# A change to a kernel

A Trainium2 kernel in Tile. Each change is traced through the code before it is run; then its result is given, and at the end why.

## The inputs

From the reference program:

~~~python
D_MODEL = 1024
BATCH = 1
SEQ = 512
DEPTH = 2
GRID_W = 64
CTX_LEN = 256
EPS = 1e-6
RET_HEADS = 4
RET_DK = 64
RET_DV = 128
RET_CHUNK = 128
RET_DECAY_EXP = (5.0, 7.0, 9.0, 11.0)
RET_ROPE_BASE = 10000.0
POOL_GROUPS = 4
POOL_GW = 128
POOL_WINDOWS = (2, 4, 8, 16)
ATT_HEADS = 8
ATT_KV_HEADS = 2
ATT_HD = 64
ATT_WINDOW = 128
ATT_BLOCK = 128
ROPE_BASE = 10000.0
MLP_HIDDEN = 4 * D_MODEL
N_BRANCH = 3
RET_QK_W = RET_HEADS * RET_DK
RET_V_W = RET_HEADS * RET_DV
ATT_Q_W = ATT_HEADS * ATT_HD
ATT_KV_W = ATT_KV_HEADS * ATT_HD
POOL_W = POOL_GROUPS * POOL_GW
CTX_SIDE_SIZES = (RET_QK_W, RET_V_W, ATT_KV_W, ATT_KV_W)
QUERY_SIDE_SIZES = (RET_QK_W, RET_V_W, ATT_Q_W, POOL_W, N_BRANCH * D_MODEL)
IN_SIZES = CTX_SIDE_SIZES + QUERY_SIDE_SIZES
CTX_SIDE_COLS = sum(CTX_SIDE_SIZES)
IN_COLS = sum(IN_SIZES)
kernel_name = 'hybrid_retention_pool_swa_dit_block'
F32 = jnp.float32
_drawn_inputs = setup_inputs
def setup_inputs(seed: int = 0) -> dict:
    key = jax.random.key(seed)
    ks = jax.random.split(key, 21)
    def nrm(k, shape, fan_in):
        return jax.random.normal(k, shape, F32) * fan_in ** -0.5
    def near_one(k, shape):
        return 1.0 + 0.02 * jax.random.normal(k, shape, F32)
    return {
        'x': jax.random.normal(ks[0], (BATCH, SEQ, D_MODEL), F32),
        'c': jax.random.normal(ks[1], (BATCH, D_MODEL), F32),
        'ctx': jax.random.normal(ks[2], (BATCH, CTX_LEN, D_MODEL), F32),
        'c_ctx': jax.random.normal(ks[3], (D_MODEL,), F32),
        'norm1_w': near_one(ks[4], (DEPTH, D_MODEL)),
        'norm2_w': near_one(ks[5], (DEPTH, D_MODEL)),
        'ada_w': nrm(ks[6], (DEPTH, D_MODEL, 6 * D_MODEL), D_MODEL),
        'ada_b': 0.02 * jax.random.normal(ks[7], (DEPTH, 6 * D_MODEL), F32),
        'w_in': nrm(ks[8], (DEPTH, D_MODEL, IN_COLS), D_MODEL),
        'ret_decay': jnp.asarray(RET_DECAY_EXP, F32)[None, None, :]
                     + 0.1 * jax.random.normal(ks[9], (DEPTH, 2, RET_HEADS), F32),
        'pool_w': nrm(ks[10], (DEPTH, POOL_GROUPS, POOL_GW, POOL_GW), POOL_GW),
        'pool_scale': near_one(ks[11], (DEPTH, POOL_W)),
        'q_norm_w': near_one(ks[12], (DEPTH, ATT_HD)),
        'k_norm_w': near_one(ks[13], (DEPTH, ATT_HD)),
        'attn_sink': 0.5 * jax.random.normal(ks[14], (DEPTH, ATT_HEADS), F32),
        'w_ret_out': nrm(ks[15], (DEPTH, RET_V_W, D_MODEL), RET_V_W),
        'w_pool_out': nrm(ks[16], (DEPTH, POOL_W, D_MODEL), POOL_W),
        'w_attn_out': nrm(ks[17], (DEPTH, ATT_Q_W, D_MODEL), ATT_Q_W),
        'w_out': nrm(ks[18], (DEPTH, D_MODEL, D_MODEL), D_MODEL),
        'w_mlp1': nrm(ks[19], (DEPTH, D_MODEL, MLP_HIDDEN), D_MODEL),
        'w_mlp2': nrm(ks[20], (DEPTH, MLP_HIDDEN, D_MODEL), MLP_HIDDEN),
    }
def setup_inputs(seed=0):
    import zlib
    import numpy as np
    out = dict(_drawn_inputs(seed))
    spreads = {}
    factors = {'norm1_w': 3.853,
     'pool_scale': 7.291,
     'q_norm_w': 8.0,
     'k_norm_w': 8.0,
     'attn_sink': 8.0,
     'norm2_w': 8.0}
    for name, (base, spread) in spreads.items():
        noise = np.random.default_rng([zlib.crc32(name.encode()), seed]).standard_normal(out[name].shape)
        drawn = base * np.exp(spread * noise) if base else spread * noise
        out[name] = __import__('jax').numpy.asarray(drawn.astype(out[name].dtype))
    for name, factor in factors.items():
        out[name] = (out[name] * factor).astype(out[name].dtype)
    return out
~~~

## The kernel

This version passes the check below. Parts that the changes do not touch are left out, as marked.

~~~python
import math
from collections import deque
from contextlib import ExitStack
import concourse.bass as bass
import concourse.tile as tile
from concourse import mybir
from concourse._compat import with_exitstack
F32 = mybir.dt.float32
F32R = mybir.dt.float32r
I32 = mybir.dt.int32
AF = mybir.ActivationFunctionType
ALU = mybir.AluOpType
AX = mybir.AxisListType
PSUM = bass.MemoryType.PSUM
P = 128
DM = 1024
KT = DM // P
SEQ = 512
NCTX = 256
TOK = SEQ + NCTX
NLT = SEQ // P
NT = TOK // P
DEPTH = 2
EPS = 1e-6
HID = 4096
# ... lines 26 to 31 stand in the diff
for _n, _w in (("ident", 128), ("mask", 640), ("rcos", 128), ("rsin", 128), ("idx", 4), ("recl", 32), ("recr", 32),
               ("relp", 128), ("reln", 128), ("mge", 128), ("mle", 128), ("acos", 256), ("asin", 256)):
    if _n == "relp":
        NKEEP = _o
    CST[_n] = (_o, _w)
    _o += _w
NCST = _o
@with_exitstack
def kernel_body(
    ctx: ExitStack,
    tc: tile.TileContext,
    x: bass.AP,
    c: bass.AP,
    cx: bass.AP,
    c_ctx: bass.AP,
# ... lines 47 to 62 left out
    w_mlp2: bass.AP,
    cst: bass.AP,
    out: bass.AP,
):
    nc = tc.nc
    V, A, T = nc.vector, nc.scalar, nc.tensor
    const = ctx.enter_context(tc.tile_pool(name="const", bufs=1))
    big = ctx.enter_context(tc.tile_pool(name="big", bufs=11))
    wp = ctx.enter_context(tc.tile_pool(name="wp", bufs=3))
    def bigt(name, dt=F32):
        return big.tile([P, 4, TOK], dt, name=name, tag="big")
    def flat(t):
        return t.rearrange("p a b -> p (a b)")
    class Weights:
        def __init__(self):
            self.plan = []
            self.raw = {}
            self.sp = {}
            self.bg = deque()
# ... lines 82 to 99 stand in the diff
                i = self.ns
# ... lines 101 to 114 stand in the diff
                    half = key[0] == "out" or key[0] in ("m1", "m2") and key[1] == 0
# ... lines 116 to 121 stand in the diff
        def tick(self):
            if self.bg:
# ... lines 124 to 130 stand in the diff
            self.dma(i + 3)
            self.split(i + 2)
            self.i += 1
            k, n = src.shape[1], src.shape[2]
            return tuple(t[:, : k * n].rearrange("p (k n) -> p k n", k=k) for t in self.sp.pop(i))
    W = Weights()
    def wslab(w, r0, nk, c0, n):
        return w[r0 : r0 + nk * P, c0 : c0 + n].rearrange("(k p) n -> p k n", p=P)
    G2 = (4, 6)
    T1 = ((C_RK, C_RV), (C_RV + 256, C_RQ))
    T2 = ((C_RG, C_RG + 256, C_AK, C_AQ, C_AQ + 256, 0, 1, 2, 3), (C_RG, C_RG + 256, C_AK, 3, 2, C_AQ, C_AQ + 256, 1, 0))
    PAIRS = ((0, 1), (2, 3), (4, 5))
    MJ = (2, 3)
    MG = ((((0, 256), (256, 256)), ((512, 256),)), (((0, 256),), ((256, 256),)))
    NG = (((0, 1, 2, 3), (4, 5)), ((0, 1), (2, 3)))
    def bslab(l, b, ft):
        w = (w_ret_out, w_pool_out, w_attn_out)[b][l][:, ft * P : (ft + 1) * P]
        if b < 2:
            return w.rearrange("(k p) n -> p k n", p=P)
        v = w.rearrange("(s g d) n -> s d g n", s=2, d=64)
        return (v[0], v[1])
    def t1_kper(l, pr):
        return 2 if l == 0 and pr == T1[0] else 4
    def tslots(l, key, cb, kh):
        W.add((key, l, cb, kh), wslab(w_in[l], kh * 512, 4, cb, 256))
# ... lines 156 to 161 stand in the diff
            if 0 < ch < 7:
                o.append(("m2", ch - 1, mlp2_groups(l, ch - 1)[0]))
        if l == 0:
            o += [("m2", 6, g) for g in NG[0]]
        else:
            o.append(("m2", 6, mlp2_groups(l, 6)[0]))
        return o
    for l in range(DEPTH):
        for pr in T1:
            kp = t1_kper(l, pr)
            for s in range(KT // kp):
                for cb in pr:
                    W.add(("t", l, cb, s), wslab(w_in[l], s * kp * P, kp, cb, 256))
        for cb in T2[l]:
            if cb < 4:
                W.add(("pu", l, cb), wslab(w_in[l], 0, 8, C_PU + cb * P, P))
            else:
                for kh in range(2):
                    tslots(l, "t", cb, kh)
        for b in range(3):
            for ft in range(G2[l] if b == 2 else 0):
                W.add(("gate", l, b, ft), wslab(w_in[l], 0, 8, C_GT + b * DM + ft * P, P))
            for ft in range(KT):
                if b < 2 or ft >= G2[l]:
                    W.add(("gate", l, b, ft), wslab(w_in[l], 0, 8, C_GT + b * DM + ft * P, P))
                W.add(("br", l, b, ft), bslab(l, b, ft))
        for gr in NG[l]:
            for cb in range(2):
# ... lines 190 to 196 stand in the diff
                for cb in range(2):
                    for kq in range(4 if o[1] == 6 else 2):
                        W.add(("m2", l, o[1], o[2], cb, kq), wslab(w_mlp2[l], o[1] * CHUNK + kq * 256, 2, cb * 512, 512))
    ident = const.tile([P, P], F32, name="ident")
    K = const.tile([P, NKEEP - P], F32, name="K")
    def C(n):
        o, w = CST[n]
        return K[:, o - P : o - P + w]
    sel = const.tile([P, 33], F32, name="sel")
    lgs = const.tile([P, DEPTH, 8], F32, name="lgs")
    cT = const.tile([P, KT, 32], F32, name="cT")
    cols = [const.tile([P, 4, KT, 2], F32, name=f"cols{l}") for l in range(DEPTH)]
    wcol = [const.tile([P, 68], F32, name=f"wcol{l}") for l in range(DEPTH)]
    Dm = const.tile([P, 4, P], F32, name="Dm")
# ... lines 211 to 219 left out
    grow = [tc.dram_tile([2, 2, DM], F32, name=f"grow{l}") for l in range(DEPTH)]
    xs = tc.dram_tile([SEQ, DM], F32, name="xs")
    def rsqrt(dst, v, n, pool):
        t = pool.tile([P, 8 if n <= 8 else 48], F32, name="rsq_t", tag="rsq_t" if n <= 8 else "rsq_T")[:, :n]
        vh = pool.tile([P, 8 if n <= 8 else 48], F32, name="rsq_v", tag="rsq_v" if n <= 8 else "rsq_V")[:, :n]
        V.tensor_scalar(out=dst.bitcast(I32), in0=v.bitcast(I32), scalar1=1, scalar2=None, op0=ALU.logical_shift_right)
        V.tensor_scalar(out=dst.bitcast(I32), in0=dst.bitcast(I32), scalar1=-1.0, scalar2=float(0x5F3759DF), op0=ALU.mult, op1=ALU.add)
        V.tensor_scalar(out=vh, in0=v, scalar1=-0.5, scalar2=None, op0=ALU.mult)
        for _ in range(3):
            V.tensor_tensor(out=t, in0=dst, in1=dst, op=ALU.mult)
            V.tensor_tensor(out=t, in0=t, in1=vh, op=ALU.mult)
            V.scalar_tensor_tensor(out=dst, in0=t, scalar=1.5, in1=dst, op0=ALU.add, op1=ALU.mult)
    def mm3(ps, ah, al, bh, bl, first, last, **kw):
        T.matmul(ps, ah, bh, start=first, stop=False, **kw)
        T.matmul(ps, ah, bl, start=False, stop=False, **kw)
        T.matmul(ps, al, bh, start=False, stop=last, **kw)
    lda = [None]
    E0, E1 = {(3, 0): V, (4, 0): V, (5, 0): V}, A
    def ada_dve(l, v, c0, wk, eng1):
        at = wk.tile([P, DM], F32, name=f"acc{l}{v}{c0}", tag="xn" if l else "jk", bufs=2 if l else 1)
        acc = [at[:, 0:512], at[:, 512:DM]]
        if eng1 is A:
            tm = wk.tile([P, DM], F32, name=f"acm{l}{v}{c0}", tag="xn", bufs=2)
        for s, (rv, ins) in enumerate(ada_load(l, v, c0, 512, nc.gpsimd)):
            lda[0] = getattr(ins, "ins", ins)
            for k in range(4):
                kk = 4 * s + k
                for st, eng in ((0, V), (1, eng1)):
                    w = cT[:, kk, st : st + 1]
                    if eng is A:
                        h = tm[:, 512 * (kk % 2) : 512 * (kk % 2) + 512] if kk else acc[st]
                        A.activation(out=h, in_=rv[:, k, :], func=AF.Copy, scale=w)
                        if kk:
                            nc.gpsimd.tensor_tensor(out=acc[st], in0=acc[st], in1=h, op=ALU.add)
                    elif kk == 0:
                        eng.tensor_scalar(out=acc[st], in0=rv[:, k, :], scalar1=w, scalar2=None, op0=ALU.mult)
                    else:
                        eng.scalar_tensor_tensor(out=acc[st], in0=rv[:, k, :], scalar=w, in1=acc[st], op0=ALU.mult, op1=ALU.add)
            yield None
        return acc
    def ada_load(l, v, c0, n, eng):
        kp = 2048 // n
        for s in range(KT // kp):
            rw = big.tile([P, 6, 512], F32, name=f"adaw{l}{v}{c0}{s}", tag="big")
            rv = rw.rearrange("p a b -> p (a b)")[:, : kp * n].rearrange("p (k n) -> p k n", k=kp)
            yield rv, eng.dma_start(out=rv, in_=wslab(ada_w[l], s * kp * P, kp, v * DM + c0, n))
    def ada(l, v, c0, n, ps_pool, ps_tag, wk, loads=None, eng1=None):
# ... lines 267 to 269 left out
        acc = None
        if eng1 is not None:
            g = ada_dve(l, v, c0, wk, eng1)
            while acc is None:
                try:
                    next(g)
                    yield 1.0
                except StopIteration as e:
                    acc = e.value
        pa = ps_pool.tile([P, 512], F32, name=f"ada{l}{v}{c0}", tag=ps_tag)
        for st in range(2 if acc else 0):
            for g in range(G):
                T.matmul(pa[32 * g : 32 * g + 32, :P], sel[:, 1 - st : 33 - st], acc[st][:, P * g : P * g + P],
                         start=(st == 0), stop=(st == 1 and not gate), skip_group_check=True, tile_position=(0, 32 * g))
        for s, (rv, ins) in enumerate(() if acc else loads or ada_load(l, v, c0, n, nc.gpsimd)):
            lda[0] = getattr(ins, "ins", ins)
            for k in range(kp):
                for g in range(G):
                    T.matmul(pa[32 * g : 32 * g + 32, :P], cT[:, kp * s + k, :], rv[:, k, P * g : P * g + P],
                             start=(s + k == 0), stop=(kp * s + k == KT - 1 and not gate), skip_group_check=True, tile_position=(0, 32 * g))
            yield 1.0
        row = wk.tile([P, P], F32, name=f"adar{l}{v}{c0}", tag="rt", bufs=2)
        if gate:
            for g in range(G):
                o = 16 + 8 * v + c0 // P + g
                T.matmul(pa[32 * g : 32 * g + 32, :P], wcol[l][:, o : o + 1].to_broadcast([P, 32]), ident, start=False, stop=True,
                         skip_group_check=True, tile_position=(0, 32 * g))
# ... lines 297 to 300 left out
        else:
            V.tensor_copy(row[: 32 * G], pa[: 32 * G, :P])
            vi = {0: 0, 1: 1, 3: 2, 4: 3}[v]
            ks = slice(c0 // P, c0 // P + G)
            pt = ps_pool.tile([P, 512], F32, name=f"adat{l}{v}{c0}", tag=ps_tag)
            T.transpose(pt[:, : 32 * G], row[: 32 * G], ident[: 32 * G, : 32 * G])
            dst = cols[l][:, vi, ks, :]
            src = pt[:, : 32 * G].rearrange("p (g q) -> p g q", g=G)[:, :, 0:2]
            bias = wcol[l][:, 16 + 8 * v : 24 + 8 * v][:, ks]
            V.tensor_tensor(out=dst, in0=src, in1=bias.unsqueeze(2).to_broadcast([P, G, 2]), op=ALU.add)
            if v in (1, 4):
                nw = (wcol[l][:, 0:8] if v == 1 else wcol[l][:, 8:16])[:, ks]
                V.scalar_tensor_tensor(out=dst, in0=dst, scalar=1.0, in1=nw.unsqueeze(2).to_broadcast([P, G, 2]), op0=ALU.add, op1=ALU.mult)
        yield 0.5
    def load_rows(l, wk, eng):
        rows = wk.tile([68, P], F32, name=f"lrows{l}", tag="rt", bufs=2)
        for src, r in ((norm1_w, 0), (norm2_w, 8), (ada_b, 16), (pool_scale, 64)):
            n = src.shape[1] // P
            eng.dma_start(out=rows[r : r + n, :], in_=src[l].rearrange("(k p) -> k p", p=P))
# ... lines 320 to 324 left out
    def log_gammas(wk):
        n = DEPTH * 8
        dec, z, u, um, eq = (wk.tile([P, n], F32, name=nm, tag=nm) for nm in ("dec", "z", "u", "um", "eq"))
        lg = lgs.rearrange("p l h -> p (l h)")
        nc.sync.dma_start(out=dec, in_=ret_decay.rearrange("l a b -> (l a b)").partition_broadcast(P))
        A.activation(out=z, in_=dec, func=AF.Exp, scale=-math.log(2.0))
        V.tensor_scalar(out=u, in0=z, scalar1=-1.0, scalar2=1.0, op0=ALU.mult, op1=ALU.add)
        A.activation(out=lg, in_=u, func=AF.Ln)
        V.tensor_scalar(out=um, in0=u, scalar1=1.0, scalar2=-1.0, op0=ALU.subtract, op1=ALU.mult)
        V.tensor_scalar(out=eq, in0=um, scalar1=0.0, scalar2=None, op0=ALU.is_equal)
        V.tensor_tensor(out=um, in0=um, in1=eq, op=ALU.add)
        V.reciprocal(out=um, in_=um)
        V.tensor_tensor(out=um, in0=um, in1=z, op=ALU.mult)
        V.tensor_tensor(out=lg, in0=lg, in1=um, op=ALU.mult)
        V.scalar_tensor_tensor(out=eq, in0=eq, scalar=-1.0, in1=z, op0=ALU.mult, op1=ALU.mult)
        V.tensor_tensor(out=lg, in0=lg, in1=eq, op=ALU.add)
    def mixer_consts(l, wk):
        K2 = wk.tile([P, NCST - NKEEP], F32, name=f"K2{l}", tag="K2", bufs=1)
# ... lines 343 to 349 left out
        V.tensor_scalar(out=nsink, in0=sinkb, scalar1=-1.0, scalar2=None, op0=ALU.mult)
        lg = lgs[:, l, :]
        for h in range(4):
            for d in range(2):
                col = lg[:, 4 * d + h : 4 * d + h + 1]
                A.activation(out=zeta[:, h, d : d + 1], in_=C("idx")[:, d : d + 1], func=AF.Exp, scale=col)
                A.activation(out=xi[:, h, d : d + 1], in_=C("idx")[:, 2 + d : 3 + d], func=AF.Exp, scale=col)
                et = wk.tile([P, P], F32, name=f"et{l}{h}{d}", tag="et")
                A.activation(out=et, in_=C("reln" if d else "relp"), func=AF.Exp, scale=col)
# ... lines 359 to 363 left out
        V.tensor_scalar(out=zeta, in0=zeta, scalar1=0.125, scalar2=None, op0=ALU.mult)
        for d in range(2):
            r = slice(64 * d, 64 * d + 64)
            A.activation(out=gC[r, :], in_=lg[r, 4 * d : 4 * d + 4], func=AF.Exp, scale=128.0)
# ... lines 368 to 371 left out
    def t_multi(specs, xh, xl, nk, kper, n, psp, tag):
        per = 512 // n
        banks = {}
        for s in range(nk // kper):
            for ci, (key, tiles, evict) in enumerate(specs):
                wh, wl = W.next(key + (s,))
                for ti, t in enumerate(tiles):
                    if s == 0 and ti % per == 0:
                        banks[ci, ti // per] = psp.tile([P, 512], F32, name=f"tg{t}", tag=tag)
                    bk = banks[ci, ti // per]
                    ps = bk[:, (ti % per) * n : (ti % per + 1) * n]
# ... lines 383 to 393 left out
    class Banks:
        def __init__(self, es, nm, **tags):
            self.p = {k: es.enter_context(tc.tile_pool(name=f"{nm}_{k}", bufs=b, space=PSUM, reuse_waits="tile")) for k, b in tags.items()}
        def tile(self, shape, dt, name, tag, bufs=None):
            return self.p[tag].tile(shape, dt, name=name, tag=tag)
# ... lines 399 to 421 left out
    def layer(l, u_in):
        last = l == DEPTH - 1
        tiles = list(range(NLT)) if last else list(range(NT))
# ... lines 425 to 428 left out
        ps = Banks(es, f"psn{l}", g=6, r=2)
        wk = es.enter_context(tc.tile_pool(name=f"wk_n{l}", bufs=1, reuse_waits="tile"))
# ... lines 431 to 436 left out
        if l == 0:
# ... lines 438 to 441 left out
            xr_in = [big.tile([P, 3, DM], F32, name=f"x0{q}", tag="big") for q in range(2)]
            xv = [xr_in[t // 3][:, t % 3, :] for t in range(NT)]
# ... lines 444 to 506 left out
        def rope_ret(dst):
            cosb = C("rcos").rearrange("p (t d) -> p t d", t=4)
            sinb = C("rsin").rearrange("p (t d) -> p t d", t=4)
            for t in range(0, 4, 2):
                ta = wk.tile([P, 2, 8, 32], F32, name=f"ra{t}", tag="sq")
                tb = wk.tile([P, 2, 8, 32], F32, name=f"rb{t}", tag="Pt")
                src = dst[:, t : t + 2, :].rearrange("p t (g d) -> p t g d", d=32)
                cb = cosb[:, t : t + 2, :].unsqueeze(2).to_broadcast([P, 2, 8, 32])
# ... lines 515 to 532 left out
        ps = Banks(es, f"psr{l}", g=3, r=5)
        esv = ExitStack()
        wkv = esv.enter_context(tc.tile_pool(name=f"wk_v{l}", bufs=1, reuse_waits="tile"))
        wk = es.enter_context(tc.tile_pool(name=f"wk_r{l}", bufs=1, reuse_waits="tile"))
# ... lines 537 to 544 left out
        def pool_gen(*gs):
            for g in gs:
                wh, wl = W.next(("pu", l, g))
# ... lines 548 to 569 left out
                for s in range(g + 1):
                    st = 1 if s == 0 else 1 << (s - 1)
                    dst = wk.tile([P, 800], F32, name=f"ps{g}{s}", tag=f"pls{s % 2}")
# ... lines 573 to 595 left out
        def ret_gen():
# ... lines 597 to 607 left out
            for i, t in enumerate(CHF):
# ... lines 609 to 614 left out
                if i < 5:
# ... lines 616 to 618 left out
                    else:
                        for h in range(4):
                            hs = slice(h * P, (h + 1) * P)
# ... lines 622 to 627 left out
            for t, pv in ((4, 3), (3, 2), (2, 1), (1, 0)):
                for h in range(4):
                    hs = slice(h * P, (h + 1) * P)
# ... lines 631 to 634 left out
            order = tiles if last else [4, 5, 0, 1, 2, 3]
            st = {}
# ... lines 637 to 664 left out
            def s_y(t):
# ... lines 666 to 670 left out
                sq = wk.tile([P, 4, P], F32, name=f"sq{t}", tag="sq")
# ... lines 672 to 678 left out
                th = wk.tile([P, 512], F32, name=f"thr{t}", tag="sq")
                A.activation(out=th, in_=rg[:, t, :], func=AF.Tanh, scale=0.5)
                V.scalar_tensor_tensor(out=th, in0=th, scalar=1.0, in1=rg[:, t, :], op0=ALU.add, op1=ALU.mult)
                for h in range(4):
                    hs = slice(h * P, (h + 1) * P)
# ... lines 684 to 700 left out
        def head_sums(src, nh, ss, tg):
            n = len(src.shape)
            sq = wk.tile([P, 512], F32, name="sqn", tag=tg, bufs=1)[:, : nh * 64].rearrange("p (h d) -> p h d", d=64)
# ... lines 704 to 711 left out
        def head_rope(src, rs, s, t, tg, eng=V):
# ... lines 713 to 768 left out
        hl = {}
# ... lines 770 to 813 left out
        ps = Banks(es, f"psa{l}", g=3, s=1, m1=2, m2=1)
        wkt = es.enter_context(tc.tile_pool(name=f"wk_t{l}", bufs=2, reuse_waits="tile"))
        wk = es.enter_context(tc.tile_pool(name=f"wk_a{l}", bufs=2, reuse_waits="tile"))
# ... lines 817 to 822 left out
        def to_hilo_att(nm):
            bh, bl = bigt(f"{nm}h{l}", F32R), bigt(f"{nm}l{l}", F32R)
            for t in tiles:
                sl = slice(t * P, (t + 1) * P)
                src = aq[:, t, :].rearrange("p (g i) -> p g i", g=4)
                A.activation(out=bh[:, :, sl], in_=src, func=AF.Copy)
                V.tensor_tensor(out=bl[:, :, sl], in0=src, in1=bh[:, :, sl].bitcast(F32), op=ALU.subtract)
            return bh, bl
        y = [bigt(f"y{l}{q}") for q in range(2)]
        def gate(b, ft, ths):
            gh, gl = W.next(("gate", l, b, ft))
            for (t0, n), th in zip(groups, ths):
                pg = ps.tile([P, 512], F32, name=f"pg{ft}{t0}", tag="g")
                for k in range(KT):
                    mm3(pg[:, :n], gh[:, k, :], gl[:, k, :], xh(k)[:, t0 : t0 + n], xl(k)[:, t0 : t0 + n], k == 0, k == KT - 1)
                    if k % 4 == 3:
                        W.tick()
                        yield 4 * 3 * n / 2400.0
                A.activation(out=th, in_=pg[:, :n], func=AF.Tanh, scale=0.5)
        th2 = []
        def gate2_gen():
            th2.append(flat(bigt(f"th2{l}"))[:, : G2[l] * ntok].rearrange("p (a n) -> p a n", n=ntok))
            for ft in range(G2[l]):
                yield from gate(2, ft, [th2[0][:, ft, t0 : t0 + n] for t0, n in groups])
        def branch_gen(b, mk):
            bh = bl = None
            for ft in range(KT):
                if b == 2 and ft < G2[l]:
                    ths = [th2[0][:, ft, t0 : t0 + n] for t0, n in groups]
                else:
                    ths = [wkt.tile([P, 512], F32, name=f"th{ft}{t0}", tag="th")[:, :n] for t0, n in groups]
                    yield from gate(b, ft, ths)
                if bh is None:
                    bh, bl = mk()
                if b == 2 and ft % 4 == 0:
                    yh[ft // 4] = bigt(f"yh{l}{ft // 4}", F32R)
                    yl[ft // 4] = bigt(f"yl{l}{ft // 4}", F32R)
                ph, pl = W.next(("br", l, b, ft))
                for (t0, n), th in zip(groups, ths):
                    pb = ps.tile([P, 512], F32, name=f"pb{ft}{t0}", tag="g")
                    for k in range(4):
                        mm3(pb[:, :n], ph[:, k, :], pl[:, k, :], bh[:, k, t0 : t0 + n], bl[:, k, t0 : t0 + n], k == 0, k == 3)
                    ysl = y[ft // 4][:, ft % 4, t0 : t0 + n]
                    if b == 0:
                        V.scalar_tensor_tensor(out=ysl, in0=th, scalar=1.0, in1=pb[:, :n], op0=ALU.add, op1=ALU.mult)
                    else:
                        V.scalar_tensor_tensor(out=th, in0=th, scalar=1.0, in1=pb[:, :n], op0=ALU.add, op1=ALU.mult)
                        V.tensor_tensor(out=ysl, in0=ysl, in1=th, op=ALU.add)
                    if b == 2:
                        hs = yh[ft // 4][:, ft % 4, t0 : t0 + n]
                        ls = yl[ft // 4][:, ft % 4, t0 : t0 + n]
                        A.activation(out=hs, in_=ysl, func=AF.Copy, scale=0.5)
                        V.scalar_tensor_tensor(out=ls, in0=ysl, scalar=0.5, in1=hs.bitcast(F32), op0=ALU.mult, op1=ALU.subtract)
                    W.tick()
                    yield 4 * 3 * n / 2400.0
        def att_gen():
            units = []
            for n in qtiles:
                if n >= NLT:
                    blks = [4, 5]
                else:
                    blks = ([n - 1] if n > 0 else []) + [n, 4, 5] + ([n + 1] if n < NLT - 1 else [])
                for p in range(4):
                    units.append((n, p, blks))
            st = {}
            qn = {}
            def prep_q(n, e):
                pt = ps.tile([P, 2, P], F32, name=f"pq{n}{e}", tag="m1")
                for p in range(2):
                    T.transpose(pt[:, p, :], aq[:, n, (2 * e + p) * P : (2 * e + p + 1) * P], ident)
                QS = [wk.tile([P, 2, P], F32R, name=f"QS{n}{e}{v}", tag=f"QS{e}{v}", bufs=1) for v in range(2)]
                for v in range(2):
                    r, o = KV[v], KV[1 - v]
                    A.activation(out=QS[v][r], in_=pt[r], func=AF.Copy)
                    V.tensor_tensor(out=QS[v][o], in0=pt[r], in1=QS[v][r].bitcast(F32), op=ALU.subtract)
                qn[n, e] = QS
            def sA(u):
# ... lines 900 to 903 left out
                nm = wk.tile([P, 2], F32, name=f"nm{n}{p}", tag="nm")
                sm = wk.tile([P, 2], F32, name=f"sm{n}{p}", tag="sm")
                Es = []
                for v in range(2):
                    S = ps.tile([P, 1024], F32, name=f"S{n}{p}{v}", tag="s")
                    runs = []
                    for i, b in enumerate(blks):
                        if runs and blks[i - 1] == b - 1 and b != 4 and (runs[-1][0] * P) // 512 == (i * P) // 512:
                            runs[-1][2] += 1
                        else:
                            runs.append([i, b, 1])
                    for bank in range(2):
                        rs_ = [r for r in runs if (r[0] * P) // 512 == bank]
                        mms = [(r, h) for h in range(2) for r in rs_]
                        for q, ((i, b, m), h) in enumerate(mms):
                            ks = slice(b * P, (b + m) * P)
                            kx = (KL if h else KH)[v][:, ks]
                            T.matmul(S[:, i * P : (i + m) * P], QS[v][:, p % 2, :], kx, start=(q == 0), stop=(h == 1), skip_group_check=True)
                    E = wk.tile([P, 640], F32, name=f"E{n}{p}{v}", tag="E", bufs=4)
                    if n >= NLT:
                        V.tensor_reduce(out=mx[:, v : v + 1], in_=S[:, :256], axis=AX.X, op=ALU.max)
                        Es.append((E, S[:, :256]))
                    else:
# ... lines 927 to 929 left out
                        Es.append((E, E[:, : nb * P]))
                    V.tensor_scalar(out=nm[:, v : v + 1], in0=mx[:, v : v + 1], scalar1=-SC, scalar2=nsink[:, 4 * v + p : 4 * v + p + 1],
                                    op0=ALU.mult, op1=ALU.min)
                    A.activation(out=E[:, : nb * P], in_=Es[v][1], func=AF.Exp, scale=SC, bias=nm[:, v : v + 1], accum_out=sm[:, v : v + 1])
                sk = sinkb.rearrange("p (v g) -> p g v", v=2)[:, p, :]
                V.tensor_tensor(out=mx, in0=nm, in1=sk, op=ALU.add)
                A.activation(out=mx, in_=mx, func=AF.Exp)
# ... lines 937 to 941 left out
                st[u[:2]] = [e for e, _ in Es]
            def sB(u):
                n, p, blks = u
                Es = st.pop(u[:2])
                nb = len(blks)
                nf = min(nb, 4)
                m2 = ps.tile([P, 4, P], F32, name=f"m2{n}{p}", tag="m2")
                PT = wk.tile([P, 2, 5, P], F32, name=f"PT{n}{p}", tag="PT", bufs=1)
                for v in range(2):
                    m1 = ps.tile([P, 4, P], F32, name=f"m1{n}{p}{v}", tag="m1")
                    for i in range(nf):
                        T.transpose(m1[:, i, :], Es[v][:, i * P : (i + 1) * P], ident)
                    A.activation(out=PT[:, v, :nf, :], in_=m1[:, :nf, :], func=AF.Copy)
                    if nb > 4:
                        T.transpose(m2[:, v, :], Es[v][:, 4 * P :], ident)
                if nb > 4:
                    V.tensor_copy(PT[:, :, 4, :], m2[:, :2, :])
                for i, b in enumerate(blks):
                    for v in range(2):
                        T.matmul(m2[KV[v], 2, :], vt[:, b, 64 * v : 64 * v + 64], PT[:, v, i, :], start=(i == 0), stop=(i == nb - 1),
                                 tile_position=(0, 64 * v), skip_group_check=True)
                V.tensor_copy(aq[:, n, p * P : (p + 1) * P], m2[:, 2, :])
            for e in range(2):
                prep_q(units[0][0], e)
            yield 3.0
            need = 8.0 if not last else 7.5
            for i in range(len(units) + 1):
# ... lines 969 to 974 left out
                yield need
        f3 = Filler(chainup(branch_gen(0, lambda: hl["r"]), branch_gen(1, lambda: to_hilo_feat(pm, "bp")), gate2_gen()))
# ... lines 977 to 979 left out
        f4 = Filler(branch_gen(2, lambda: to_hilo_att("ba")))
        f4.drain()
        es.close()
        esv.close()
        es = ExitStack()
        ps = Banks(es, f"pso{l}", g=6, t=2)
        wk = es.enter_context(tc.tile_pool(name=f"wk_m{l}", bufs=2, reuse_waits="tile"))
        xr = [big.tile([P, 3, DM], F32, name=f"xr{l}{q}", tag="big") for q in range(2)]
        for t in tiles:
            if l == 0:
                s = x[t * P : (t + 1) * P, :] if t < NLT else cx[(t - NLT) * P : (t - NLT + 1) * P, :]
            else:
                s = xs[t * P : (t + 1) * P, :]
            nc.gpsimd.dma_start(out=xr[t // 3][:, t % 3, :], in_=s)
# ... lines 994 to 1000 stand in the diff
        g1 = load_g(0)
        def resid(gs, cb):
            def ev(bk, ts):
                t = ts[0]
                g = gs[0 if t < NLT else 1][:, cb * 512 : cb * 512 + 512]
                tmp = wk.tile([P, 512], F32, name=f"rt{t}", tag="rt")
                xv = xr[t // 3][:, t % 3, cb * 512 : cb * 512 + 512]
                V.tensor_tensor(out=tmp, in0=bk, in1=g, op=ALU.mult)
                V.tensor_tensor(out=xv, in0=xv, in1=tmp, op=ALU.add)
            return ev
        yhk = lambda k: yh[k // 4][:, k % 4, :]
        ylk = lambda k: yl[k // 4][:, k % 4, :]
        u2h = [bigt(f"u2h{l}{q}", F32R) for q in range(2)]
        u2l = [bigt(f"u2l{l}{q}", F32R) for q in range(2)]
# ... lines 1015 to 1023 stand in the diff
                for k in range(KT):
                    mm3(ph[:, :n], wh[:, k, :], wl[:, k, :], u2hk(k)[:, t0 : t0 + n], u2lk(k)[:, t0 : t0 + n], k == 0, k == KT - 1)
                    if k % 4 == 3:
# ... lines 1027 to 1032 stand in the diff
                A.activation(out=hh[:, j, t0 : t0 + n], in_=a[:, :n], func=AF.Copy)
                V.tensor_tensor(out=hl_[:, j, t0 : t0 + n], in0=a[:, :n], in1=hh[:, j, t0 : t0 + n].bitcast(F32), op=ALU.subtract)
            js = range(4)
            if ch == 0:
                ws = {}
                for i, gs in enumerate(MG[l]):
                    for j in range(MJ[l]):
                        if i == 0:
                            ws[j] = W.next(("m1", l, 0, j))
                        for t0, n in gs:
                            yield from part(j, ws[j], t0, n, i > 0)
                    yield None
                js = range(MJ[l], 4)
            for j in js:
                w = W.next(("m1", l, ch, j))
                for t0, n in groups:
                    yield from part(j, w, t0, n)
        def mlp_gen():
# ... lines 1051 to 1056 stand in the diff
                    for cb in range(2):
                        yield from t_gemm(("m2", l, ch, gr, cb), lambda k: hs[ch + k // 4][0][:, k % 4, :],
                                          lambda k: hs[ch + k // 4][1][:, k % 4, :], nk, 2, 512, gr, ps, "g", resid(g2, cb))
                        if last and ch == 6:
                            store_x(512 * cb, 512)
                    if not last and ch == 6:
                        yield None
        fm = Filler(mlp_gen())
        def store_x(c0=0, n=DM):
            for t in range(NLT):
                nc.sync.dma_start(out=(out if last else xs)[t * P : (t + 1) * P, c0 : c0 + n], in_=xr[t // 3][:, t % 3, c0 : c0 + n])
        def early():
            for u in fm.gen:
                if u is None:
                    return
        for q, gr in enumerate(NG[l]):
            for cb in range(2):
                for _ in t_gemm(("out", l, gr, cb), yhk, ylk, KT, 2, 512, gr, ps, "g", resid(g1, cb)):
# ... lines 1075 to 1077 left out
            norm_group(gr, [xr[t // 3][:, t % 3, :] for t in gr], cl[:, 3], cl[:, 2], u2h, u2l, wk, ps, "t")
        early()
        g2 = load_g(1)
        if not last:
            layer_consts(l + 1, ps, "t", load_rows(l + 1, wk, nc.gpsimd))
            for _ in chainup(*[ada(l + 1, v, c0, 512, ps, "t", wk, None, E1) for v in range(6) for c0 in (0, 512)]):
                fm.adv(8.0)
        un_ = None
        if not last:
            nh = [bigt(f"uh{l + 1}{q}", F32R) for q in range(2)]
            nl = [bigt(f"ul{l + 1}{q}", F32R) for q in range(2)]
            un_ = (nh, nl)
        for gr in NG[0] if not last else ():
# ... lines 1091 to 1093 left out
            norm_group(gr, [xr[t // 3][:, t % 3, :] for t in gr], cols[l + 1][:, 1], cols[l + 1][:, 0], nh, nl, wk, ps, "t")
# ... lines 1095 to 1097 left out
    def norm_stats(ts, xts, outs, wk):
# ... lines 1099 to 1101 left out
        for i in range(n):
            junk = outs[i] if outs is not xts else wk.tile([P, DM], F32, name=f"jk{ts[i]}", tag="jk", bufs=1)
            A.activation(out=junk, in_=xts[i], func=AF.Square, accum_out=ss[:, i : i + 1])
        V.tensor_scalar(out=ss[:, :n], in0=ss[:, :n], scalar1=1.0 / DM, scalar2=EPS, op0=ALU.mult, op1=ALU.add)
# ... lines 1106 to 1108 left out
    def norm_mod(ts, xns, q, a, sh, uh, ul, wk, psp, tag):
        s = 0 if ts[0] < NLT else 1
        n = len(ts) * P
        pt = psp.tile([P, 2, 256], F32, name=f"xt{ts[0]}{q}", tag=tag)
        u = wk.tile([P, 2, 256], F32, name=f"un{ts[0]}{q}", tag="un", bufs=3)
# ... lines 1114 to 1116 left out
        for e in range(2):
            kk = 2 * q + e
            if e:
                A.activation(out=u[:, e, :n], in_=pt[:, e, :n], func=AF.Identity, scale=a[:, kk, s : s + 1], bias=sh[:, kk, s : s + 1])
# ... lines 1121 to 1123 left out
        sl = slice(ts[0] * P, ts[0] * P + n)
        ks = slice(2 * (q % 2), 2 * (q % 2) + 2)
        hv = uh[q // 2][:, ks, sl]
        A.activation(out=hv, in_=u[:, :, :n], func=AF.Copy)
        V.tensor_tensor(out=ul[q // 2][:, ks, sl], in0=u[:, :, :n], in1=hv.bitcast(F32), op=ALU.subtract)
    def norm_group(ts, xts, a, sh, uh, ul, wk, psp, tag):
        xns = [wk.tile([P, DM], F32, name=f"xn{t}", tag="xn", bufs=2) for t in ts[:2]]
        if len(ts) > 2:
            xb = big.tile([P, 3, DM], F32, name=f"xnb{ts[0]}", tag="big")
# ... lines 1133 to 1141 left out
def _constants():
# ... lines 1143 to 1157 left out
    def angles(pos, base, half):
        fr = np.power(f(base), -np.arange(half, dtype=f) / f(half)).astype(f)
# ... lines 1160 to 1168 left out
    put("asin", np.sin(an))
    put("idx", np.stack([P - 1 - p, p, p + 1, P - p], 1))
    rl, rr = np.zeros((4, 8), f), np.zeros((4, 8), f)
    for g, w in enumerate(WINDOWS):
        h = w // 2
        rl[g, :h] = f(1) / (np.arange(h) + h).astype(f)
        rr[g, : h - 1] = f(1) / (w - 1 - np.arange(h - 1)).astype(f)
    put("recl", np.broadcast_to(rl.reshape(1, 32), (P, 32)))
    put("recr", np.broadcast_to(rr.reshape(1, 32), (P, 32)))
    return k
_INS = ['x', 'c', 'ctx', 'c_ctx', 'norm1_w', 'norm2_w', 'ada_w', 'ada_b', 'w_in', 'ret_decay', 'pool_w', 'pool_scale',
        'q_norm_w', 'k_norm_w', 'attn_sink', 'w_ret_out', 'w_pool_out', 'w_attn_out', 'w_out', 'w_mlp1', 'w_mlp2']
def kernel(**inputs):
    import numpy as _np
    import concourse.bacc as _bacc
# ... lines 1184 to 1190 stand in the diff
        if name in ("x", "c", "ctx"):
            a = a.reshape(a.shape[1:] if name != "c" else (-1,))
        arrays[f"in_{name}_dram"] = a
        args.append(nc.dram_tensor(f"in_{name}_dram", a.shape, _mybir.dt.from_np(a.dtype), kind="ExternalInput").ap())
    args.append(nc.dram_tensor("out_0_dram", (SEQ, DM), _mybir.dt.float32, kind="ExternalOutput").ap())
    with _tile.TileContext(nc, schedule_with_timeline_sim=True) as tc:
        kernel_body(tc, *args)
    r = _run(nc, [arrays], core_ids=[0])
    return r.results[0]["out_0_dram"].reshape(1, SEQ, DM)
~~~

## The check

Each version is built for the chip and then run in the instruction-level simulator with its race detector on. The run must end, and the outputs must be finite and agree with the reference within bounds. A version can fail by a data race, a semaphore race, a deadlock, NaN or inf, wrong values, a read of memory that it has not written, or a refusal by the build. The simulator fills memory that was never written with NaN and refuses most reads of bytes that still belong to an earlier tile. Tile gives a tile its slot at its first write; tiles of one tag take their slots in the order in which the code first writes them, while other ready work may be reordered; a deadlock over slots is found when the kernel is built.

## Change 1, to the kernel above

~~~diff
--- before.py
+++ after.py
@@ -26,6 +26,8 @@
 CHUNK = 512
 NEG = -1.0e30
 WINDOWS = (2, 4, 8, 16)
+STR = (1,)
+NSC = 6
 C_RK, C_RV, C_AK, C_RQ, C_RG, C_AQ, C_PU, C_GT = 0, 256, 768, 1024, 1280, 1792, 2304, 2816
 CST = {}
 _o = 0
@@ -82,18 +84,25 @@
             self.i = 0
             self.nd = 0
             self.ns = 0
-        def add(self, key, src):
-            self.plan.append((key, src if isinstance(src, tuple) else (src,)))
+            self.nr = 0
+        def add(self, key, src, pre=None, name=None):
+            self.plan.append((key, src if isinstance(src, tuple) else (src,), pre, name or len(self.plan)))
+        def load(self, name, src):
+            k, n = src[0].shape[1], src[0].shape[2]
+            r = wp.tile([P, 1024], F32, name=f"wr{self.nr}", tag="raw", bufs=6)
+            self.nr += 1
+            m = P // len(src)
+            for q, sq in enumerate(src):
+                nc.sync.dma_start(out=r[q * m : (q + 1) * m, : k * n].rearrange("p (k n) -> p k n", k=k), in_=sq)
+            self.raw[name] = r
         def dma(self, upto):
             while self.nd <= min(upto, len(self.plan) - 1):
-                i = self.nd
-                src = self.plan[i][1]
-                k, n = src[0].shape[1], src[0].shape[2]
-                r = wp.tile([P, 1024], F32, name=f"wr{i}", tag="raw")
-                m = P // len(src)
-                for q, sq in enumerate(src):
-                    nc.sync.dma_start(out=r[q * m : (q + 1) * m, : k * n].rearrange("p (k n) -> p k n", k=k), in_=sq)
-                self.raw[i] = r
+                key, src, pre, name = self.plan[self.nd]
+                if pre is None:
+                    self.load(name, src)
+                else:
+                    for nm, ap in pre[0]:
+                        self.load(nm, (ap,))
                 self.nd += 1
         def split(self, upto):
             while self.ns <= min(upto, len(self.plan) - 1):
@@ -101,14 +110,16 @@
                 src = self.plan[i][1][0]
                 m = src.shape[1] * src.shape[2]
                 box = {}
-                key = self.plan[i][0]
-                eng = V if key[0] in ("m1", "m2") and not (key[0] == "m1" and key[1:3] == (1, 0) and key[3] > 1) or key[:2] == ("t", 0) and key[2] < C_AK else nc.gpsimd
-                def piece(i=i, a=0, b=512, box=box, eng=eng):
+                key, _, pre, name = self.plan[i]
+                if pre is not None and pre[1]:
+                    self.bg.append((i, lambda pre=pre: self.combine(pre[1])))
+                eng = V if key[0] == "s2" or key[0] in ("m1", "m2") and not (key[0] == "m1" and key[1:3] == (1, 0) and key[3] > 1) or key[:2] == ("t", 0) and key[2] < C_AK else nc.gpsimd
+                def piece(i=i, a=0, b=512, box=box, eng=eng, name=name):
                     if not box:
                         box["h"] = wp.tile([P, 1024], F32R, name=f"wh{i}", tag="wh")
                         box["l"] = wp.tile([P, 1024], F32R, name=f"wl{i}", tag="wl")
                         self.sp[i] = (box["h"], box["l"])
-                    r = self.raw[i]
+                    r = self.raw[name]
                     A.activation(out=box["h"][:, a:b], in_=r[:, a:b], func=AF.Copy)
                     eng.tensor_tensor(out=box["l"][:, a:b], in0=r[:, a:b], in1=box["h"][:, a:b].bitcast(F32), op=ALU.subtract)
                 for a in range(0, m, 512):
@@ -116,6 +127,12 @@
                     e = {"eng": nc.gpsimd if a else V} if half else {}
                     self.bg.append((i, lambda a=a, piece=piece, e=e: piece(a=a, b=a + 512, **e)))
                 self.ns += 1
+        def combine(self, op):
+            o, a, b, f = op
+            t = wp.tile([P, 1024], F32, name=f"wr{self.nr}", tag="raw", bufs=6)
+            self.nr += 1
+            nc.gpsimd.tensor_tensor(out=t, in0=self.raw[a], in1=self.raw[b], op=f)
+            self.raw[o] = t
         def start(self):
             self.dma(2)
             self.split(1)
@@ -124,7 +141,7 @@
                 self.bg.popleft()[1]()
         def next(self, key):
             i = self.i
-            want, (src, *_) = self.plan[i]
+            want, (src, *_) = self.plan[i][:2]
             assert want == key, (want, key)
             while self.bg and self.bg[0][0] <= i:
                 self.tick()
@@ -156,6 +173,12 @@
     def mlp2_groups(l, ch):
         return NG[0] if l == 0 and ch >= 6 else (tuple(range(NT if l == 0 else NLT)),)
     def mlp_order(l):
+        if l in STR:
+            o = [("m1", 0)]
+            for ch in range(1, NSC):
+                o += [("m1", ch), ("s2", ch - 1)]
+            o += [("s2", NSC - 1), ("fold",), ("m1", 6), ("m1", 7)]
+            return o + [("m2", 6, g) for g in (NG[0] if l == 0 else mlp2_groups(l, 6))]
         o = []
         for ch in range(8):
             o.append(("m1", ch))
@@ -190,7 +213,18 @@
                 for kq in range(4):
                     W.add(("out", l, gr, cb, kq), wslab(w_out[l], kq * 256, 2, cb * 512, 512))
         for o in mlp_order(l):
-            if o[0] == "m1":
+            if o[0] == "fold":
+                continue
+            if o[0] == "s2":
+                q = [[wslab(w_mlp2[l], o[1] * CHUNK + kh * 256, 2, c * 512, 512) for c in range(2)] for kh in range(2)]
+                nm = lambda x: (l, o[1], x)
+                sub, b11, b12, b21, b22, t1, t2, t3, t4 = ALU.subtract, *(nm(x) for x in ("11", "12", "21", "22", "t1", "t2", "t3", "t4"))
+                for pq, loads, op, of in ((1, [(b11, q[0][0])], None, b11), (5, [(b12, q[0][1])], (t1, b12, b11, sub), t1),
+                                          (6, [(b22, q[1][1])], (t2, b22, t1, sub), t2), (3, [], None, b22),
+                                          (7, [], (t3, b22, b12, sub), t3), (2, [(b21, q[1][0])], None, b21),
+                                          (4, [], (t4, b21, t2, sub), t4)):
+                    W.add(("s2", l, o[1], pq), q[0][0], (loads, op), of)
+            elif o[0] == "m1":
                 for j in range(4):
                     W.add(("m1", l, o[1], j), wslab(w_mlp1[l], 0, 8, o[1] * CHUNK + j * P, P))
             else:
@@ -994,7 +1028,7 @@
         def load_g(i):
             gs = []
             for s in range(1 if last else 2):
-                gt = wk.tile([P, DM], F32, name=f"g{i}{s}", tag=f"gb{s}", bufs=1)
+                gt = wp.tile([P, DM], F32, name=f"g{i}{s}", tag="raw", bufs=6) if l in STR else wk.tile([P, DM], F32, name=f"g{i}{s}", tag=f"gb{s}", bufs=1)
                 nc.gpsimd.dma_start(out=gt, in_=grow[l][i, s].partition_broadcast(P))
                 gs.append(gt)
             return gs
@@ -1015,9 +1049,82 @@
         u2hk = lambda k: u2h[k // 4][:, k % 4, :]
         u2lk = lambda k: u2l[k // 4][:, k % 4, :]
         hs = {}
+        strass = l in STR
+        nu = len(tiles) // 2
+        HT = nu * P
+        acc = {}
+        def strassen(ch):
+            hb = hs.pop(ch)
+            ob = [big.tile([P, 3 * DM], F32R, name=f"ob{l}{ch}{q}", tag="big") for q in range(2)]
+            oh, ol, tmp = [], [], []
+            for q in range(3):
+                o = ob[q // 2][:, (q % 2) * 1536 : (q % 2) * 1536 + 1536]
+                oh.append(o[:, : 2 * HT].rearrange("p (k n) -> p k n", k=2))
+                ol.append(o[:, 2 * HT : 4 * HT].rearrange("p (k n) -> p k n", k=2))
+            for q in range(2):
+                o = ob[1][:, 1536 + q * 768 : 1536 + q * 768 + 2 * HT].bitcast(F32)
+                tmp.append(o.rearrange("p (k n) -> p k n", k=2))
+            blk = lambda th, kh: hb[:, 2 * kh : 2 * kh + 2, th * HT : th * HT + HT]
+            add, sub = ALU.add, ALU.subtract
+            pre = {5: (0, blk(1, 0), blk(1, 1), add), 6: (1, tmp[0], blk(0, 0), sub), 3: (0, blk(0, 1), tmp[1], sub), 7: (1, blk(0, 0), blk(1, 0), sub)}
+            raw = {1: blk(0, 0), 2: blk(0, 1), 4: blk(1, 1)}
+            order = (1, 5, 6, 3, 7, 2, 4)
+            def prep(q):
+                pq, s = order[q], q % 3
+                if pq in pre:
+                    d, a, b, f = pre[pq]
+                    V.tensor_tensor(out=tmp[d], in0=a, in1=b, op=f)
+                    src = tmp[d]
+                else:
+                    src = raw[pq]
+                A.activation(out=oh[s], in_=src, func=AF.Copy)
+                V.tensor_tensor(out=ol[s], in0=src, in1=oh[s].bitcast(F32), op=sub)
+            dst = {1: (0, 0), 5: (1, 1), 6: (0, 1), 3: (0, 1), 7: (1, 1), 2: (0, 0), 4: (1, 0)}
+            chain = {1: "x", 6: "x", 7: "x", 4: "x", 5: "y", 3: "y", 2: "z"}
+            banks = {}
+            if not acc:
+                acc[0] = [big.tile([P, 3, DM], F32, name=f"acc{l}{q}", tag="big") for q in range(2)]
+            seen = acc.setdefault("seen", set())
+            prep(0)
+            prep(1)
+            for q, pq in enumerate(order):
+                if q + 2 < 7:
+                    prep(q + 2)
+                wh, wl = W.next(("s2", l, ch, pq))
+                s = q % 3
+                for i in range(nu):
+                    key = chain[pq], i
+                    new = key not in banks
+                    if new:
+                        banks[key] = ps.tile([P, 512], F32, name=f"st{l}{ch}{pq}{i}", tag="g")
+                    bk = banks[key]
+                    c = slice(i * P, i * P + P)
+                    for k in range(2):
+                        mm3(bk, oh[s][:, k, c], ol[s][:, k, c], wh[:, k, :], wl[:, k, :], new and k == 0, k == 1, skip_group_check=True)
+                    th, cb = dst[pq]
+                    t = th * nu + i
+                    av = acc[0][t // 3][:, t % 3, cb * 512 : cb * 512 + 512]
+                    if (t, cb) in seen:
+                        V.tensor_tensor(out=av, in0=bk, in1=av, op=ALU.add)
+                    else:
+                        seen.add((t, cb))
+                        A.activation(out=av, in_=bk, func=AF.Copy)
+                    W.tick()
+                    yield 6 * 512 / 2400.0
+        def fold():
+            for t in tiles:
+                av = acc[0][t // 3][:, t % 3, :]
+                xv = xr[t // 3][:, t % 3, :]
+                V.tensor_tensor(out=av, in0=av, in1=g2[0 if t < NLT else 1], op=ALU.mult)
+                V.tensor_tensor(out=xv, in0=xv, in1=av, op=ALU.add)
+                yield 0.0
         def mlp1(ch):
-            hh, hl_ = bigt(f"hh{l}{ch}", F32R), bigt(f"hl{l}{ch}", F32R)
-            hs[ch] = (hh, hl_)
+            base = strass and ch < NSC
+            if base:
+                hb = hs[ch] = bigt(f"hb{l}{ch}")
+            else:
+                hh, hl_ = bigt(f"hh{l}{ch}", F32R), bigt(f"hl{l}{ch}", F32R)
+                hs[ch] = (hh, hl_)
             def part(j, w, t0, n, tick=True):
                 wh, wl = w
                 ph = ps.tile([P, 512], F32, name=f"ph{j}{t0}", tag="g")
@@ -1027,6 +1134,11 @@
                         if tick:
                             W.tick()
                         yield 4 * 3 * n / 2400.0
+                if base:
+                    a = hb[:, j, t0 : t0 + n]
+                    A.activation(out=a, in_=ph[:, :n], func=AF.Relu)
+                    A.activation(out=a, in_=a, func=AF.Square)
+                    return
                 a = wk.tile([P, 512], F32, name=f"ha{j}{t0}", tag="un", bufs=3)
                 A.activation(out=a[:, :n], in_=ph[:, :n], func=AF.Relu)
                 V.tensor_tensor(out=a[:, :n], in0=a[:, :n], in1=a[:, :n], op=ALU.mult)
@@ -1051,6 +1163,10 @@
             for o in mlp_order(l):
                 if o[0] == "m1":
                     yield from mlp1(o[1])
+                elif o[0] == "s2":
+                    yield from strassen(o[1])
+                elif o[0] == "fold":
+                    yield from fold()
                 else:
                     _, ch, gr = o
                     nk = 8 if ch == 6 else 4
@@ -1184,7 +1300,7 @@
     import concourse.tile as _tile
     from concourse import mybir as _mybir
     from concourse.bass_utils import run_bass_kernel_spmd as _run
-    nc = _bacc.Bacc("TRN2", target_bir_lowering=False, num_devices=1)
+    nc = _bacc.Bacc("TRN2", target_bir_lowering=False, num_devices=1, dynamic_dma_scratch_size=4096)
     arrays, args = {}, []
     for name in _INS + ["consts"]:
         a = _constants() if name == "consts" else _np.ascontiguousarray(inputs[name])
~~~

### Trace

1. Hunks in diff order.
 - `STR = (1,)`, `NSC = 6`: layer 1 only, chunks 0 to 5.
 - `add`/`load`/`dma`: tag "raw" in `wp` goes from 3 to 6 slots of 4096 B; raw tiles are keyed by name.
 - `split`/`combine`: a gpsimd subtraction makes derived raw tiles t1 to t4; the pieces read `self.raw[name]`.
 - `next`: slices the plan entry to two fields.
 - `mlp_order` and the plan: new keys "s2" and "fold".
 - `load_g`: in layer 1 the gain rows move to tag "raw".
 - `strassen`, `fold`: new tiles `ob` (2) and `acc` (2) in tag "big"; PSUM tag "g" banks.
 - `mlp1`: one F32 `hb` replaces the `hh`/`hl_` pair for chunks below 6; Relu then Square in place on ScalarE.
 - `mlp_gen`: dispatch of the new orders.
 - `Bacc(... dynamic_dma_scratch_size=4096)`: shrinks the DMA scratch.

2. SBUF space. "raw" grows by 3 x 4096 = 12288 B per partition. The Trainium skill's SBUF page gives a 16 KiB per-partition descriptor scratch; from 16384 to 4096 frees 12288 B. Layer 1's "gb0" tile also leaves `wk`. The pool "big" stays at `bufs=11`; no hunk touches it. The full total cannot be formed, but the net growth is nil.

3. Plan and consumption order. For layer 1 the order is m1 0, m1 1, s2 0, m1 2, s2 1, ..., m1 5, s2 4, s2 5, fold, m1 6, m1 7, m2 6. The plan skips "fold", and `fold()` takes no weights. Plan pq order is 1,5,6,3,7,2,4, equal to `order`. The keys match the assert in `next`.

4. Do the raw tiles fit six slots? At `next(j)` the load for j+3 is written, and the combine for j+2 follows in the ticks. First writes run b11, b12, b22, t1, t2, b21, t3, n0 and n1 (next m1), t4. Before t2, b11 can go, since t1 and the s0 pieces are its readers. Before t3, t1 can go, read by t2 and the s1 pieces. At t3 the live ones are b12, b22, t2, b21, t3, which is 5, plus g2, which is 6. After t3, b12 and b22 can go, so n0 and n1 fit, and t3 can go after the pq 7 pieces, so t4 fits. The count closes at exactly 6.

5. Are the names written before they are read? b22 is loaded under pq 6, read by t2, then by pq 3 with an empty load list, then by t3. The bg queue is in plan order, so each combine precedes the pieces that read its result. gpsimd takes two SBUF operands in `combine`, with no PSUM. This closes.

6. Algebra. With A blocks from `blk(th, kh)`: S1=A21+A22, S2=S1-A11, S4=A12-S2, S3=A11-A21; T1=B12-B11, T2=B22-T1, T3=B22-B12, T4=B21-T2. Chain x holds P1, P1+P6, P1+P6+P7, then +P4; chain y holds P5, P5+P3; z holds P2. C11=P1+P2, C12=(P1+P6)+(P5+P3), C22=P5+(P1+P6+P7), C21=x at the end. These are the Winograd sums, so `dst` and `chain` agree.

7. PSUM banks. Chains x, y, z times i in {0,1} need 6 banks; "g" has 6. `start` is `new and k == 0`, one group per bank of 512 fp32. Each later product in a chain must wait until the eviction has read the bank, a write after a read. This closes for values, but the ordering matters in step 9.

8. Slots of "big" in layer 1 during s2 0. Each tile is at most 12288 B: `bigt` 4 x 768 x 4, `xr` 3 x 1024 x 4, `ob` 3072 x 4. The live tiles are:
 - `xr`, 2 tiles: tokens t=0..2 and t=3; read by `fold` and `store_x`.
 - `u2h`, 2, and `u2l`, 2: read by m1 2 up to m1 7, still ahead.
 - `hb` of chunk 0 and of chunk 1: 2, because m1 1 precedes s2 0 and chunk 1 is read only by s2 1.
 That is 8. `prep(0)` writes `oh[0]` in `ob[0]`, slot 9. `prep(1)` writes `tmp[0]` in `ob[1]`, slot 10. The eviction of pq 1 writes t=0, which is `acc[0][0]`, slot 11. The eviction of pq 5 has dst (1,1), so t = 1*2 + i: t=2 is again the first acc tile, and t=3 gives `acc[0][3 // 3]`, the second one. It is the twelfth tile for eleven slots.

9. Can one of the eleven be freed before that write? `ob[0]` is used until pq 4, `ob[1]` until pq 2. `xr`, `u2h`, `u2l` and hb of chunk 1 are read by later phases, and m1 2 onward comes after in code order. The acc tile stays until fold. One candidate is hb of chunk 0. Its last read is `prep(6)` (pq 4, `blk(1, 1)`), which also writes `oh[0]` because 6 % 3 = 0.
 `oh[0]` was last filled by `prep(3)` for pq 3 (q=3), so `prep(6)` must wait for pq 3's matmuls. For i=1, pq 3 accumulates into bank ("y", 1), the bank pq 5 used for t=3. That matmul must wait until pq 5's eviction `A.activation(out=av, in_=bk, func=AF.Copy)` has read the bank. That eviction is the very instruction waiting for the twelfth slot.
 The cycle, if hb 0 is the tile that must be freed, is: acc tile 2 needs hb 0 freed; hb 0 needs `prep(6)`; `prep(6)` needs pq 3 at i=1; pq 3 needs pq 5's eviction into acc tile 2.

10. Could reordering evade it? The dependencies in the cycle are data, bank and slot ones. Running m1 2 or later cannot free `u2h`: m1 7 follows fold. Could hb 1 take its slot later instead? Its first write precedes `ob`'s in code order within the tag, so it holds a slot. The former code needed only 2 + 4 + 4 = 10 here, with two `hh`/`hl_` pairs, so its constant of 11 was consistent.

11. Remaining places. `part` in base mode writes hb tokens 0 to 511, which are the ones `blk` reads with HT = 256. `fold` uses g2, assigned before the generator resumes. The m2 6 step uses hs[6] and hs[7], still tuples. Square in place on ScalarE reads bytes that Relu wrote, ordered by Tile. No further fault appears.

12. Weighing. The raw tag fits at exactly six, the algebra is right and the space balances. The tag "big" needs twelve tiles at once with eleven slots, and the only tile that could be freed waits on the blocked eviction. This is independent of the schedule and met while building. The forecast is a slot deadlock at the second acc tile in the first s2 chunk.

Verdict before the run: it deadlocks (chance of passing: 6 in 100).

### Result

The version deadlocked.

~~~text
DeadlockException: Deadlock detected!
Tile ob111_18293 (needed by I-18296, InstTensorTensor from kernel.py::1076) is waiting for a slot of tag 'big' of pool 'big' (bufs=11); all of that tag's slots are held by acc10_17975, acc11_17976, hb11_17832, hb12_18151, ob110_18292, u2h10_17120, u2h11_17121, u2l10_17122, u2l11_17123, xr10_17112, xr11_17113.
Tile wh271_18396 (needed by I-18398, InstActivation from kernel.py::123) is waiting for a slot of tag 'wh' of pool 'wp' (bufs=3); all of that tag's slots are held by wh268_18320, wh269_18347, wh270_18365.
Tile wr277_18436 (needed by I-18437, InstTensorTensor from kernel.py::134) is waiting for a slot of tag 'raw' of pool 'wp' (bufs=6); all of that tag's slots are held by g10_17795, wr272_18337, wr273_18356, wr274_18387, wr275_18404, wr276_18426.
If the tiles on a line above must be live at the same time, raise bufs= for their tag or give some of them another tag.
  line 1312, in kernel: with _tile.TileContext(nc, schedule_with_timeline_sim=True) as tc:
~~~

## Trying a fix

The first line of the message names chunk 1 of layer 1. Eleven slots of "big" hold `xr` (2), `u2h` and `u2l` (4), `acc` (2), `hb11`, `hb12` and `ob110`; `ob111`, first written by the subtraction into `tmp[0]`, is the twelfth. Both `acc` tiles stand placed, so the build got past the point where step 9 stops, and the same total of twelve returns here. `hb11` is read up to `prep(6)`, later than the blocked write. `hb12` is live because `mlp_order` puts ("m1", ch) before ("s2", ch - 1). The "wh" and "raw" lines follow: the products that would free those slots wait for `prep(1)`. A repair must keep one slot fewer live. A twelfth slot costs 12288 B and the enlarged "raw" already took the freed scratch, so each product phase should follow its own m1.

~~~diff
--- before.py
+++ after.py
@@ -175,8 +175,8 @@
     def mlp_order(l):
         if l in STR:
-            o = [("m1", 0)]
-            for ch in range(1, NSC):
-                o += [("m1", ch), ("s2", ch - 1)]
-            o += [("s2", NSC - 1), ("fold",), ("m1", 6), ("m1", 7)]
+            o = []
+            for ch in range(NSC):
+                o += [("m1", ch), ("s2", ch)]
+            o += [("fold",), ("m1", 6), ("m1", 7)]
             return o + [("m2", 6, g) for g in (NG[0] if l == 0 else mlp2_groups(l, 6))]
         o = []
~~~

With one `hb` live, a chunk needs 2 + 4 + 2 + 2 + 1 = 11 slots, and the next `hb` waits only for reads that precede it. Plan and consumption share `mlp_order`, so the keys still match. "raw" keeps its peak of six, `g2` included, even when two loads of the next m1 precede `t4`. The margin is nil in both tags, and numbers, races or the small DMA scratch may hide a second fault; passing is more likely than not. Chance of passing: 74 in 100.

The patched version was refused by the build.

~~~text
DOES NOT COMPILE: [INTERNAL_ERROR] [NCC_INLA001] Unhandled exception with message: === BIR verification failed ===
Reason: Instruction output is consumed by FP32r matmult I-17894 but is not rounded to FP32r
Instruction: I-17838
Opcode: TensorTensor
Instruction Source: (TensorTensor: I-17838)Source Kernel "kernel:"File "kernel.py",line 1076
Output index: 0
Argument AP:
Access Pattern: [[3072,128],[1,512]]
Offset: 1536
Memory Location: {ob101_17833}@SB<0,128544>(128x12288)#Internal DebugInfo: <ob101_17833||[128, 3072]>
[cut]
~~~

### A second try, on top of the first

The first fault is gone: no slot deadlock is reported, and a build check that it hid now speaks. The output of I-17838, a TensorTensor at line 1076, lies in `ob101` at offset 1536 with 512 elements. That is `tmp[0]`, since `tmp` starts at `ob[1][:, 1536 ...]` and is 2 * HT = 512 wide. It is written through `.bitcast(F32)`, hence not rounded to FP32r. The same tile holds `oh[2]` and `ol[2]` at offsets 0 to 1023, which `mm3` feeds to FP32r matmuls. The named elements are not matmul operands, so the check likely judges the tile as a whole. The rest of the message is cut. `tmp[1]` at 2304 has the same slip. The two scratch blocks need an F32 tile of their own. The tag "un" of `wk` already has three slots, and `part` uses [P, 512] F32 of it, so no space or slot of "big" is added.

~~~diff
--- before.py
+++ after.py
@@ -1063,5 +1063,5 @@
                 ol.append(o[:, 2 * HT : 4 * HT].rearrange("p (k n) -> p k n", k=2))
             for q in range(2):
-                o = ob[1][:, 1536 + q * 768 : 1536 + q * 768 + 2 * HT].bitcast(F32)
+                o = wk.tile([P, 512], F32, name=f"stt{l}{ch}{q}", tag="un", bufs=3)[:, : 2 * HT]
                 tmp.append(o.rearrange("p (k n) -> p k n", k=2))
             blk = lambda th, kh: hb[:, 2 * kh : 2 * kh + 2, th * HT : th * HT + HT]
~~~

Every write into `ob` is then an FP32r output, from the Copy or from the subtraction, and `tmp` is read only by ScalarE and VectorE. Two scratch tiles per chunk fit three slots, and the next chunk's first writes wait only for earlier reads; "big" stays at eleven. What remains untested is everything at run time: races, the smaller DMA scratch and the rounding of the product sums. That leaves a fair but not certain chance. Chance of passing: 77 in 100.

The patched version passed the check.

The run confirms both cures for the check, though not on a chip: eleven "big" tiles suffice, and scratch in "un" satisfies the verifier. Given up is the m1 of the next chunk ahead of this chunk's products. The second patch changes no value and no matmul operand: the refused elements were scratch that no matmul reads, so it only satisfies the verifier, while the first patch removes the deadlock. One word in the first try is false: `tmp[0]` comes not from a "subtraction" but from `5: (0, blk(1, 0), blk(1, 1), add)`.

## Why change 1 failed

A tile needs a slot at its first write, and that write waits while every slot of the tag is held by another tile that is still live. This comes from the statement of Tile under "The check" and from the message. Before the change, the `hh`/`hl_` pairs of two chunks with `xr`, `u2h` and `u2l` made ten tiles for eleven slots.

The first patch uncovered a second rule, which the build's message states for a TensorTensor: its output, if an FP32r matmul consumes it, must be rounded to FP32r. The refused write went to scratch inside an F32R tile, so the check likely takes the tile as the unit. The former code kept F32 scratch such as `a` in a separate F32 tile of `wk` and wrote the `hh`/`hl_` tiles as F32R.

On a chip. The build stops while the instructions are being ordered, so no program exists and nothing reaches a chip.

The trace in hindsight. The forecast of a slot deadlock in "big" was right. Step 8's kind of inventory decided it, one chunk later than step 8 made it.

Step 9, "That eviction is the very instruction waiting for the twelfth slot", is false: a TensorTensor into a chunk 1 `ob` tile waits. Step 12's "second acc tile in the first s2 chunk" is false too, and step 8 names the wrong twelfth tile. Step 12's "the only tile that could be freed waits on the blocked eviction" falls with them, since no `hb` or `ob` tile of chunk 0 is among the holders. The printed lines do not explain how chunk 0 got past its own count of twelve.

Step 11's "No further fault appears" is false: the verifier refused the F32 scratch in `ob`.

Six "raw" slots did suffice in the patched version with g2 still among them, so the full "raw" tag was likely a consequence; the run does not test step 4's count in the old phase order. Step 2's space sum could not be formed, but no run was refused for space.

To carry over. When a change adds long-lived tiles and per-chunk scratch to a shared tag, list its live tiles in the first chunk and in a steady chunk, and compare each count with `bufs`. For the tile that does not fit, check whether any holder's last reader runs without it. Keep unrounded F32 scratch out of a tile that FP32r matmuls read.
